# A change to a kernel

A Trainium2 kernel in Tile. Each change is traced through the code before it is run; then its result is given, and at the end why.

## The inputs

From the reference program:

~~~python
D_MODEL = 1024
BATCH = 1
SEQ = 1024
DEPTH = 1
DEC_BATCH = 8
DEC_SEQ = 1
PAST_LEN = 8192
PAGE_SIZE = 128
N_META = 16
D_MIX = D_MODEL
HG_WIDTH = D_MIX // 2
HG_HEAD_DIM = 128
HG_HEADS = HG_WIDTH // HG_HEAD_DIM
HG_CHUNK = 64
SSM_WIDTH = D_MIX - HG_WIDTH
SSM_HEAD_DIM = 64
SSM_HEADS = SSM_WIDTH // SSM_HEAD_DIM
SSM_GROUPS = 2
SSM_STATE = 128
SSM_CHUNK = 128
CONV_WIDTH = 4
CONV_DIM = SSM_WIDTH + 2 * SSM_GROUPS * SSM_STATE
D_FF = 2816
D_IN_PROJ = 4 * HG_WIDTH + SSM_WIDTH + CONV_DIM + SSM_HEADS
SPLITS = (HG_WIDTH, 2 * HG_WIDTH, 3 * HG_WIDTH, 4 * HG_WIDTH,
          4 * HG_WIDTH + SSM_WIDTH, 4 * HG_WIDTH + SSM_WIDTH + CONV_DIM)
EPS = 1e-6
kernel_name = 'hymba_hgrn2_mamba2_macaron_step'
_drawn_inputs = setup_inputs
def setup_inputs(seed: int = 0) -> dict:
    key = jax.random.key(seed)
    ks = jax.random.split(key, 32)
    f32 = jnp.float32
    def nrm(k, shape, scale):
        return scale * jax.random.normal(k, shape, f32)
    L = DEPTH
    dt0 = jnp.exp(jax.random.uniform(ks[20], (L, SSM_HEADS), f32, math.log(1e-3), math.log(1e-1)))
    return {
        'x_prompt': nrm(ks[0], (BATCH, SEQ, D_MODEL), 1.0),
        'x_sample': nrm(ks[1], (DEC_BATCH, DEC_SEQ, D_MODEL), 1.0),
        'state_hgrn': nrm(ks[2], (L, DEC_BATCH, HG_HEADS, HG_HEAD_DIM, HG_HEAD_DIM), 0.3),
        'state_ssm': nrm(ks[3], (L, DEC_BATCH, SSM_HEADS, SSM_HEAD_DIM, SSM_STATE), 0.1),
        'state_conv': nrm(ks[4], (L, DEC_BATCH, CONV_WIDTH - 1, CONV_DIM), 1.0),
        'meta_tokens': nrm(ks[5], (N_META, D_MODEL), 1.0),
        'lb_logits': nrm(ks[6], (L + 1, HG_WIDTH), 0.5),
        'norm_ffn1': 1.0 + nrm(ks[7], (L, D_MODEL), 0.02),
        'w_ffn1_gate': nrm(ks[8], (L, D_MODEL, D_FF), D_MODEL ** -0.5),
        'w_ffn1_up': nrm(ks[9], (L, D_MODEL, D_FF), D_MODEL ** -0.5),
        'w_ffn1_down': nrm(ks[10], (L, D_FF, D_MODEL), D_FF ** -0.5),
        'norm_mix': 1.0 + nrm(ks[11], (L, D_MODEL), 0.02),
        'w_in': nrm(ks[12], (L, D_MODEL, D_IN_PROJ), D_MODEL ** -0.5),
        'hg_norm': 1.0 + nrm(ks[13], (L, HG_WIDTH), 0.02),
        'conv_w': nrm(ks[14], (L, CONV_WIDTH, CONV_DIM), CONV_WIDTH ** -0.5),
        'conv_b': nrm(ks[15], (L, CONV_DIM), 0.01),
        'dt_bias': dt0 + jnp.log(-jnp.expm1(-dt0)),
        'a_log': jnp.log(jax.random.uniform(ks[21], (L, SSM_HEADS), f32, 1.0, 16.0)),
        'd_skip': 1.0 + nrm(ks[16], (L, SSM_HEADS), 0.1),
        'ssm_norm': 1.0 + nrm(ks[17], (L, SSM_WIDTH), 0.02),
        'w_out': nrm(ks[18], (L, D_MIX, D_MODEL), D_MIX ** -0.5),
        'norm_ffn2': 1.0 + nrm(ks[19], (L, D_MODEL), 0.02),
        'w_ffn2_gate': nrm(ks[22], (L, D_MODEL, D_FF), D_MODEL ** -0.5),
        'w_ffn2_up': nrm(ks[23], (L, D_MODEL, D_FF), D_MODEL ** -0.5),
        'w_ffn2_down': nrm(ks[24], (L, D_FF, D_MODEL), D_FF ** -0.5),
        'norm_final': 1.0 + nrm(ks[25], (D_MODEL,), 0.02),
    }
def setup_inputs(seed=0):
    import zlib
    import numpy as np
    out = dict(_drawn_inputs(seed))
    spreads = {}
    factors = {'norm_ffn1': 4.262,
     'hg_norm': 8.0,
     'conv_b': 4.043,
     'ssm_norm': 5.452,
     'norm_ffn2': 8.0,
     'norm_final': 2.804}
    for name, (base, spread) in spreads.items():
        noise = np.random.default_rng([zlib.crc32(name.encode()), seed]).standard_normal(out[name].shape)
        drawn = base * np.exp(spread * noise) if base else spread * noise
        out[name] = __import__('jax').numpy.asarray(drawn.astype(out[name].dtype))
    for name, factor in factors.items():
        out[name] = (out[name] * factor).astype(out[name].dtype)
    return out
~~~

## The kernel

This version passes the check below. Parts that the changes do not touch are left out, as marked.

~~~python
import math
from contextlib import ExitStack
import concourse.bass as bass
import concourse.tile as tile
from concourse import mybir
from concourse.masks import make_identity
from concourse._compat import with_exitstack
F32 = mybir.dt.float32
F32R = mybir.dt.float32r
U8 = mybir.dt.uint8
AF = mybir.ActivationFunctionType
ALU = mybir.AluOpType
PSUM = bass.MemoryType.PSUM
DRAM = bass.MemoryType.DRAM
P = 128
D = 1024
KT = D // P
NM = 16
SEQ = 1024
TP = NM + SEQ
NS = 8
T = TP + NS
DFF = 2816
EPS = 1e-6
Q = T // 4
CHUNKS = [(0, 350), (350, 350), (700, 348)]
CW = 350
SW = 1056
# ... lines 29 to 34 left out
class Pack:
    def __init__(self, K, tag="s"):
        self.K = K
        self.tag = tag
        self.left = 0
    def tile(self, shape, dt=F32):
        n = 1
        for s in shape[1:]:
            n *= s
        if n > self.left:
            self.cur = self.K.slot(self.tag)
            self.left = SW
        t = self.cur[: shape[0], SW - self.left : SW - self.left + n]
        self.left -= n
        if len(shape) == 3:
            t = t.rearrange("p (a b) -> p a b", a=shape[1])
        elif len(shape) == 4:
            t = t.rearrange("p (a b c) -> p a b c", a=shape[1], b=shape[2])
        return t
class Core:
    def __init__(self, ctx, tc):
        self.nc = tc.nc
        self.tc = tc
        ent = ctx.enter_context
        self.const = ent(tc.tile_pool(name="const", bufs=1))
# ... lines 60 to 70 stand in the diff
    def slot(self, tag, w=SW, dt=F32):
        t = self.big.tile([P, SW], dt, tag=tag, name=self.uid(tag), bufs=SLOTS[tag])
        return t[:, :w]
    def t(self, w=CW):
        t = self.tmp.tile([P, 2 * Q], F32, tag="t", name=self.uid("t"), bufs=9)
        return t[:, :w]
# ... lines 77 to 84 stand in the diff
        return Pack(self, tag)
    def ws(self, dt=F32R):
        return self.wsp.tile([P, 1024], dt, tag="ws", name=self.uid("ws"))
    def weights(self, ap):
        n, c = 512 // ap.shape[-1], ap.shape[-1]
        out = []
        for part in [ap[:, b] for b in range(ap.shape[1])] if len(ap.shape) == 4 else [ap[:, k : k + n] for k in range(0, ap.shape[1], n)]:
            raw = self.raw()
            self.nc.sync.dma_start(raw.rearrange("p (k c) -> p k c", k=n), part)
            out.append(self.split_w(raw))
        return [[t[:, 512 * i + k * c : 512 * i + k * c + c] for t in out for k in range(n)] for i in range(2)]
    def split_w(self, raw, t=None):
        t = self.ws() if t is None else t
        w = raw.shape[1]
        self.split(raw, t[:, :w], t[:, 512 : 512 + w])
        return t
    def split(self, src, hi, lo):
        self.nc.scalar.copy(hi, src)
        self.nc.vector.tensor_sub(lo, src, hi.bitcast(F32))
    def mm3(self, ps, whi, wlo, xhi, xlo, first, last, more=False):
        mm = self.nc.tensor.matmul
        mm(ps, whi, xhi, start=first, stop=False, skip_group_check=more)
        mm(ps, whi, xlo, start=False, stop=False, skip_group_check=more)
        mm(ps, wlo, xhi, start=False, stop=last, skip_group_check=more)
    def rstd(self, out, ps, w, after=None):
        nc = self.nc
        if after is not None:
            with self.tc.issue_after(after.ins):
# ... lines 113 to 117 left out
        nc.scalar.activation(q, ps, AF.Ln, bias=self.eps)
        nc.scalar.activation(r, q, AF.Exp, scale=-0.5, bias=self.lna)
        nc.vector.scalar_tensor_tensor(q, r, -1.0, r, ALU.mult, ALU.mult)
        nc.vector.scalar_tensor_tensor(q, ps, EPS, q, ALU.add, ALU.mult)
        nc.vector.scalar_tensor_tensor(out, q, 3.0 * 2.0 ** (-2.0 / 3.0), r, ALU.add, ALU.mult)
def rstd_wide(K, v, r, after):
    nc = K.nc
    with K.tc.issue_after(after.ins):
        ld = nc.scalar.preload_act_table_set("natural_log_exp_and_others")
    with K.tc.issue_after(ld.ins):
        parts = [(v[:, s : s + T // 2], r[:, s : s + T // 2]) for s in (0, T // 2)]
        for vp, rp in parts:
            nc.scalar.activation(rp, vp, AF.Ln)
        for vp, rp in parts:
            nc.scalar.activation(rp, rp, AF.Exp, scale=-0.5, bias=K.lna)
        nc.vector.tensor_mul(v, v, r)
        nc.vector.scalar_tensor_tensor(v, v, -1.0, r, ALU.mult, ALU.mult)
        nc.vector.scalar_tensor_tensor(r, v, 3.0 * 2.0 ** (-2.0 / 3.0), r, ALU.add, ALU.mult)
class Norm:
    def __init__(self, K, h):
        self.K, self.h = K, h
        self.rt = {}
        self.sq = {}
    def r(self, q):
        return self.rt[q // 2][:, (q % 2) * Q : (q % 2) * Q + Q]
    def add(self, k, q):
        K = self.K
        hs = self.h[k][:, q * Q : q * Q + Q]
        if k == 0:
            self.sq[q] = K.t(Q)
            self.an = K.nc.scalar.activation(self.sq[q], hs, AF.Square)
        else:
            t = K.t(Q)
            self.an = K.nc.scalar.activation(t, hs, AF.Square)
            K.nc.gpsimd.tensor_add(self.sq[q], self.sq[q], t)
    def end(self, q, table=True):
        K = self.K
        if q % 2 == 0:
            self.rt[q // 2] = K.t(2 * Q)
        ps = K.psm()
        K.nc.tensor.matmul(ps[:, :Q], K.ones[D], self.sq[q], start=True, stop=True)
        K.rstd(self.r(q), ps[:, :Q], Q, self.an if table else None)
def new_x(K):
    K.xhi, K.xlo = ([K.slot("u", T, F32R) for k in range(KT)] for i in range(2))
def plain_x(K, norm, wcol, q):
    cs = slice(q * Q, q * Q + Q)
    xn = {}
    def job(k):
        if k < KT:
            xn[k] = K.t(Q)
            K.nc.vector.scalar_tensor_tensor(xn[k], norm.h[k][:, cs], wcol[:, k : k + 1], norm.r(q), ALU.mult, ALU.mult)
            K.nc.scalar.copy(K.xhi[k][:, cs], xn[k])
        if k > 0:
            K.nc.vector.tensor_sub(K.xlo[k - 1][:, cs], xn[k - 1], K.xhi[k - 1][:, cs].bitcast(F32))
    return [lambda k=k: job(k) for k in range(KT + 1)]
ORDER = (1, 6, 2, 5, 7, 3, 4)
class Blocks:
    def __init__(self, K, half):
        self.K, self.half = K, half
        self.b, self.op = {}, {}
    def scaled(self, norm, wcol):
        for p, k0, n in ((1, 0, 0), (7, 0, 1), (2, 4, 0), (3, 4, 1)):
            q = 2 * self.half + n
            self.b[p] = self.K.slot("u", T)
            for k in range(4):
                self.K.nc.vector.scalar_tensor_tensor(self.b[p][:, k * Q : k * Q + Q], norm.h[k0 + k][:, q * Q : q * Q + Q], wcol[:, k0 + k : k0 + k + 1], norm.r(q), ALU.mult, ALU.mult)
    def sums(self):
        K, b = self.K, self.b
        nc = K.nc
        for p, x, y in ((5, 7, 1), (6, 3, 5), (7, 3, 7), (4, 2, 6)):
            if p not in b:
                b[p] = K.slot("u", T)
            nc.vector.tensor_sub(b[p], b[x], b[y])
    def split(self, p):
        K = self.K
        self.op[p] = K.slot("u", T, F32R), K.slot("u", T, F32R)
        K.split(self.b[p], *self.op[p])
def proj(K, wh, wl, evac, chunks=(0, 1, 2)):
    for c in chunks:
        c0, w = CHUNKS[c]
        ps = K.psum()[:, :w]
        for k in range(KT):
            K.mm3(ps, wh[k], wl[k], K.xhi[k][:, c0 : c0 + w], K.xlo[k][:, c0 : c0 + w], k == 0, k == KT - 1)
        evac(c0, w, ps)
def proj_first(K, units):
    for c in range(3):
        for wh, wl, evac in units:
            proj(K, wh, wl, evac, (c,))
class Steps:
    def __init__(self):
        self.steps = []
        self.at = {}
    def before(self, i, fn):
        self.at.setdefault(max(i, 0), []).append(fn)
    def add(self, mm, post=None):
        self.steps.append((mm, post))
    def run(self):
        for i, (mm, post) in enumerate(self.steps):
            for fn in self.at.pop(i, ()):
                fn()
            mm()
            if post:
                post()
# ... lines 221 to 405 stand in the diff
    nc = K.nc
    cst = K.const
    K.ident = cst.tile([P, P], F32, name="ident")
    make_identity(nc, K.ident)
    K.ones = {}
    for n in (1, D):
        K.ones[n] = cst.tile([P, P], F32, name=f"ones{n}")
        nc.vector.memset(K.ones[n], 1.0 / n)
    K.eps = cst.tile([P, 1], F32, name="eps")
    nc.vector.memset(K.eps, EPS)
    K.lna = cst.tile([P, 1], F32, name="lna")
    nc.vector.memset(K.lna, -math.log(2.0) / 3.0)
def parameters(K, a):
# ... lines 419 to 427 left out
    ps = K.psm()
    nc.tensor.transpose(ps[:, :n], prm[:n, :], K.ident[:n, :n])
    K.col = K.const.tile([P, n], F32, name="col")
    nc.vector.tensor_copy(K.col, ps[:, :n])
    K.pc = {name: K.col[:, o : o + r] for name, (o, r) in off.items()}
def constants_mix(K, a):
    nc = K.nc
    cst = K.const
    K.st = K.pack()
    K.tri = cst.tile([P, P], F32, name="tri")
    nc.gpsimd.affine_select(K.tri, K.ones[1], pattern=[[1, P]], compare_op=ALU.is_ge, fill=0.0, base=0, channel_multiplier=-1)
    K.mid = cst.tile([P, P], U8, name="mid")
    nc.gpsimd.tensor_copy(K.mid, K.ident)
    K.mask = {}
    for m in LEVELS[:5]:
        nb = 64 // m
        f = K.sml.tile([P, 64], F32, tag="mf", name=K.uid("mf"))
        fv = f.rearrange("p (b i) -> p b i", i=m)
        on = K.ones[1][:, :64].rearrange("p (b i) -> p b i", i=m)
        nc.gpsimd.affine_select(fv, on, pattern=[[-2 * m, nb], [0, m]], compare_op=ALU.is_ge, fill=0.0, base=0, channel_multiplier=1)
# ... lines 448 to 450 left out
        K.mask[m] = u
    l0, l1 = K.pc["lb_logits"][:, 0:4], K.pc["lb_logits"][:, 4:8]
    e = K.st.tile([P, 12])
# ... lines 454 to 459 left out
    K.lb = cst.tile([P, 4], F32, name="lb")
    K.oml = cst.tile([P, 4], F32, name="oml")
    nc.vector.tensor_mul(K.lb, e[:, 0:4], e[:, 8:12])
    nc.vector.tensor_scalar(K.oml, K.lb, -1.0, 1.0, ALU.mult, ALU.add)
    K.dtb = K.st.tile([P, 8])
    nc.sync.dma_start(K.dtb, a["dt_bias"].to_broadcast([P, 8]))
    K.an = K.st.tile([P, 8])
# ... lines 467 to 469 left out
    K.dcol = K.st.tile([P, 4])
    for hf in range(2):
        nc.sync.dma_start(K.dcol[64 * hf : 64 * hf + 64, :], a["d_skip"].rearrange("l (j f) -> f l j", f=2)[hf].to_broadcast([64, 4]))
    K.sel16 = cst.tile([16, 8], F32, name="sel16")
    s2 = K.sml.tile([16, 8], F32, tag="s2", name="s2", bufs=1)
# ... lines 475 to 477 left out
def token_rows(i, meta, prompt, sample):
    if i == 0:
        return [(0, NM, meta), (NM, P - NM, prompt[0 : P - NM, :])] if meta is not None else [(NM, P - NM, prompt[0 : P - NM, :])]
# ... lines 481 to 484 left out
class Input:
    def __init__(self, K, a, wcol, ops):
        self.K, self.wcol, self.ops = K, wcol, ops
        nc = K.nc
        meta, prompt, sample = a["meta_tokens"], a["x_prompt"][0], a["x_sample"].rearrange("b s d -> (b s) d")
        self.x, self.xs, self.n = [], {}, []
        for i in range(9):
            xt = K.slot("s" if i < 8 else "u", w=D)
            n = 0
            for r0, nr, src in token_rows(i, meta, prompt, sample):
                (nc.scalar if i % 2 else nc.sync).dma_start(xt[r0 : r0 + nr], src)
                n = r0 + nr
            self.x.append(xt)
            self.n.append(n)
        self.st = K.sml.tile([P, 3, 9], F32, tag="st0", name="st0", bufs=1)
        nc.vector.memset(self.st, 1.0)
        self.d = K.dram.tile([D, T], F32, name="xT")
    def norm(self, tiles):
        nc = self.K.nc
        for i in tiles:
            n = self.n[i]
            self.xs[i] = self.K.slot("u", w=D)
# ... lines 507 to 513 left out
    def place(self, i):
        K = self.K
        nc = K.nc
        n = self.n[i]
        for b in range(2):
# ... lines 519 to 522 left out
            for q in range(4):
                c0, c1 = max(P * i, q * Q), min(P * i + n, q * Q + Q)
                if c0 < c1:
# ... lines 526 to 528 left out
                    dst = blk[p].rearrange("p (k t) -> p k t", k=4)[:, :, c0 - q * Q : c1 - q * Q]
# ... lines 530 to 532 left out
        K = self.K
# ... lines 534 to 551 left out
def ssm_project(K, a, o):
# ... lines 553 to 563 left out
        ps = K.psum()
# ... lines 565 to 570 left out
    ps = K.psm()
# ... lines 572 to 575 left out
    K.xs = []
    def unit(k):
        rt = K.slot("u", w=T + 3)
        nc.gpsimd.memset(rt[:, 0:3], 0.0)
        left = [3]
# ... lines 581 to 604 left out
    proj_first(K, [unit(k) for k in range(3)])
# ... lines 606 to 610 left out
def ssm_decay(K, dtT):
    nc = K.nc
    ps = K.psm()
# ... lines 614 to 616 left out
    st = K.st
    def small(name):
        return st.tile([P, 80])
    K.dt = small("dt")
# ... lines 621 to 643 left out
    K.da = da
# ... lines 645 to 649 left out
    K.cum = small("cum")
# ... lines 651 to 653 left out
    last = small("last")
    nc.vector.tensor_copy(last[:, 0:72], pc_[:, 128:200])
    K.wdec = small("wdec")
# ... lines 657 to 660 left out
    K.ecl = small("ecl")
# ... lines 662 to 666 left out
    K.cumd = K.dram.tile([72, P], F32, name="cumd")
    nc.sync.dma_start(K.cumd, ct)
def ssm_scan(K, a, o):
    nc = K.nc
    st = K.st
# ... lines 672 to 675 left out
    for c, (t0, n) in enumerate(CT):
# ... lines 677 to 681 left out
        cs = slice(t0, t0 + n)
# ... lines 683 to 706 left out
        py = K.psm()
# ... lines 708 to 721 left out
        ps = K.psm()
# ... lines 723 to 737 left out
    K.y = xs
def ssm_samples(K, a, o):
# ... lines 740 to 746 left out
    st = K.pack()
# ... lines 748 to 795 left out
        def ev(c0, w, ps, y=K.y[i]):
# ... lines 797 to 803 left out
def ssm_norm(K, g, tag):
# ... lines 805 to 810 left out
    for c0, w in CHUNKS:
        cs = slice(c0, c0 + w)
        ps = K.psm()[:, :w]
# ... lines 814 to 819 left out
def hgrn_project(K, a, hd, which, jobs=3):
# ... lines 821 to 830 left out
        nc.scalar.activation(k, ps, AF.Sigmoid, scale=-1.0)
# ... lines 832 to 839 left out
    def load(x):
        ahead.append(K.weights(wv[:, :, cols[x] + hd * P : cols[x] + hd * P + P]))
# ... lines 842 to 853 left out
def hgrn_scan(K, a, o, hd, u):
# ... lines 855 to 857 left out
        return K.sml.tile([r, w], F32, tag=tag, name=K.uid(tag), bufs=1)
# ... lines 859 to 861 left out
    for half in range(2):
        ps = K.psm()
# ... lines 864 to 867 left out
    ps = K.psm()
# ... lines 869 to 874 left out
    qs = small("qs", P, 24)
    for i, src in enumerate((q, f, kg)):
# ... lines 877 to 886 left out
    for half in range(2):
        ps = K.psm()
        for i in range(4):
            cs = slice(512 * half + P * i, 512 * half + P * (i + 1))
# ... lines 891 to 895 left out
    for li, m in enumerate(LEVELS):
        nb = 64 // m
        w = TP if m < 16 else 1024
        ps = K.psm()
# ... lines 900 to 923 left out
        fn = fp.tile([P, n])
# ... lines 925 to 930 left out
    for half in range(2):
        ps = K.psm()
# ... lines 933 to 936 left out
    ps = K.psm()
# ... lines 938 to 941 left out
    for part in range(3):
        pu = K.psm()
        cc = range(4 * part, min(4 * part + 4, NC))
        for c in cc:
            i = c - 4 * part
            lk, lv = (kt[:, P * c : P * c + P], vt[:, P * c : P * c + P]) if c < 8 else (kt8, vt8)
            nc.tensor.matmul(pu[:, i * P : (i + 1) * P], lk, lv, start=True, stop=True)
        for c in cc:
            i = c - 4 * part
            dst = ss[:, c] if c < 8 else s9
            if c == 0:
                nc.vector.tensor_copy(dst, pu[:, 0:P])
            else:
                fc = fe[:, c : c + 1] if c < 8 else f16[:, 64:65]
                nc.vector.scalar_tensor_tensor(dst, ss[:, c - 1], fc, pu[:, i * P : (i + 1) * P], ALU.mult, ALU.add)
    nc.sync.dma_start(o["hgrn_prompt"][0, 0, hd], s9)
    pieces = []
    for half in range(2):
        po = K.psm()
        for i in range(4):
            c = 4 * half + i
# ... lines 963 to 966 left out
        pieces.append((po, 512 * half, 512))
    po8 = K.psm()
    nc.tensor.matmul(po8[:, 0:16], vt8, p8, start=True, stop=False)
    nc.tensor.matmul(po8[:, 0:16], ss[:, 7], qf[:, 1024:TP], start=False, stop=True)
    def samples(b0):
        sb = K.raw().rearrange("p (b v) -> p b v", b=4)
        vb = K.raw().rearrange("p (b v) -> p b v", b=4)
        nc.sync.dma_start(sb, a["state_hgrn"][0, b0 : b0 + 4, hd].rearrange("b k v -> k b v"))
        nc.sync.dma_start(vb, vd[b0 : b0 + 4].partition_broadcast(P))
        nc.gpsimd.tensor_mul(sb, sb, qs[:, 8 + b0 : 12 + b0, None].broadcast_to([P, 4, P]))
        nc.gpsimd.tensor_mul(vb, vb, qs[:, 16 + b0 : 20 + b0, None].broadcast_to([P, 4, P]))
        nc.gpsimd.tensor_add(sb, sb, vb)
        for i in range(4):
            b = b0 + i
            nc.tensor.matmul(po8[:, 16 + b : 17 + b], sb[:, i], qs[:, b : b + 1], start=True, stop=True)
        nc.sync.dma_start(o["hgrn_sample"][0, b0 : b0 + 4, hd].rearrange("b k v -> k b v"), sb)
    K.jobs += [lambda: samples(0), lambda: samples(4)]
    pieces.append((po8, 1024, 24))
    return pieces
def hgrn_out(K, hd, pieces, g, tag):
    nc = K.nc
    v, r = K.slot(tag, w=T), K.slot(tag, w=T)
    for ps, c0, w in pieces:
        cs = slice(c0, c0 + w)
        nc.scalar.activation(v[:, cs], ps[:, :w], AF.Square)
        nc.vector.scalar_tensor_tensor(g[:, cs], ps[:, :w], K.pc["hg_norm"][:, hd : hd + 1], g[:, cs], ALU.mult, ALU.mult)
    for ps, c0, w in pieces:
        cs = slice(c0, c0 + w)
        pr = K.psm()
        nc.tensor.matmul(pr[:, :w], K.ones[1], v[:, cs], start=True, stop=True)
        an = nc.scalar.activation(v[:, cs], pr[:, :w], AF.Identity, scale=1.0 / P, bias=K.eps)
    rstd_wide(K, v, r, an)
    nc.vector.tensor_mul(g, g, r)
def out_proj(K, a, h, part, ops, half, after=None):
    wv = a["w_out"][0].rearrange("(b s k p) c -> s p b k c", p=P, s=2, b=2)[part]
    for u in range(4):
        wh, wl = K.weights(wv[:, :, :, u * 256 : (u + 1) * 256])
        for ot in (2 * u, 2 * u + 1):
            os_ = slice((ot % 2) * P, (ot % 2) * P + P)
            for q in (2 * half, 2 * half + 1):
                cs = slice(q * Q, q * Q + Q)
                ps = K.psum()[:, :Q]
                for k in range(4):
                    hi, lo = ops[k]
                    K.mm3(ps, wh[k][:, os_], wl[k][:, os_], hi[:, cs], lo[:, cs], k == 0, k == 3)
                K.nc.vector.tensor_add(h[ot][:, cs], h[ot][:, cs], ps)
                if after:
                    after(ot, q)
def final(K, a, o, h, nf, yt, i):
    nc = K.nc
    t0, n = P * i, min(P, T - P * i)
    pss = []
    st = K.sml.tile([P, 4], F32, tag="ssq", name=K.uid("ssq"))
    for b in range(2):
        ps = K.psm()
        for k in range(4):
            nc.tensor.transpose(ps[:n, k * P : (k + 1) * P], h[4 * b + k][:, t0 : t0 + n], K.ident)
        nc.scalar.activation(yt[:n, 512 * b : 512 * b + 512], ps[:n], AF.Square, accum_out=st[:n, b : b + 1])
        pss.append(ps)
    nc.vector.tensor_add(st[:n, 0:1], st[:n, 0:1], st[:n, 1:2])
    token_rstd(K, st[:n, 0:1], st[:n, 2:3], st[:n, 3:4])
    for b in range(2):
        qs = slice(512 * b, 512 * b + 512)
        nc.vector.scalar_tensor_tensor(yt[:n, qs], pss[b][:n], st[:n, 2:3], nf[:n, qs], ALU.mult, ALU.mult)
    for r0, nr, dst in token_rows(i, None, o["y_prompt"][0], o["y_sample"].rearrange("b s d -> (b s) d")):
        nc.sync.dma_start(dst, yt[r0 : r0 + nr])
@with_exitstack
def body(ctx, tc, a, o):
    nc = tc.nc
    K = Core(ctx, tc)
    constants(K, a)
    parameters(K, a)
    wn1, wnm, wn2 = K.pc["norm_ffn1"], K.pc["norm_mix"], K.pc["norm_ffn2"]
    hsp = K.dram.tile([D, T], F32, name="hspill")
    ops = [Blocks(K, i) for i in range(2)]
    x = Input(K, a, wn1, ops)
    for tiles in (range(5), range(5, 9)):
        x.norm(tiles)
        for i in tiles:
            x.place(i)
# ... lines 1047 to 1057 stand in the diff
            jobs.extend(plain_x(K, nm, wnm, q))
        jobs = []
        def some(n):
# ... lines 1061 to 1074 stand in the diff
    def spill(i, t):
        nc.sync.dma_start(md[i * P : (i + 1) * P, :], t)
    ssm_project(K, a, o)
    K.jobs = ssm_samples(K, a, o)
    ssm_scan(K, a, o)
    nc.sync.dma_start(o["conv_sample"][0, :, 0:2, :], a["state_conv"][0, :, 1:3, :])
    kept = []
    for hd in range(NH):
        u = hgrn_project(K, a, hd, "qfv")
        pieces = hgrn_scan(K, a, o, hd, u)
        if hd == 0:
            ssm_gate(K, a, 0)
            ssm_norm(K, 0, "s")
            for i in range(2):
                spill(2 + i, K.y[i])
        u.update(hgrn_project(K, a, hd, "g"))
        hgrn_out(K, hd, pieces, u["g"], "s" if hd < 3 else "u")
        if hd < 2:
            spill(hd, u["g"])
        else:
            kept.append(u["g"])
    ssm_gate(K, a, 1)
    kept += K.y[2:]
    opa = [(K.xhi[i], K.xlo[i]) for i in range(4)]
    for c0, w in CHUNKS:
        cs = slice(c0, c0 + w)
        for i, (hi, lo) in enumerate(opa):
            t = K.t(w)
            nc.sync.dma_start(t, md[i * P : (i + 1) * P, cs])
            K.split(t, hi[:, cs], lo[:, cs])
    ssm_norm(K, 1, "u")
    h = []
    for k in range(KT):
        t = K.slot("s", T)
        nc.sync.dma_start(t, hsp[k * P : (k + 1) * P, :])
        h.append(t)
    out_proj(K, a, h, 0, opa, 0)
    opb = []
    for t in kept:
        hi, lo = K.slot("u", T, F32R), K.slot("u", T, F32R)
# ... lines 1115 to 1124 stand in the diff
            nf2.end(q)
            if q == 1:
                keep2(0)
    out_proj(K, a, h, 1, opb, 0, after2)
    out_proj(K, a, h, 0, opa, 1)
    out_proj(K, a, h, 1, opb, 1, after2)
    ops2 = [Blocks(K, i) for i in range(2)]
    def blocks2(half):
        if half:
# ... lines 1134 to 1151 stand in the diff
    "a_log", "d_skip", "ssm_norm", "w_out", "norm_ffn2", "w_ffn2_gate", "w_ffn2_up", "w_ffn2_down", "norm_final",
]
_OUTS = [
    ("y_prompt", (1, SEQ, D)),
    ("y_sample", (NS, 1, D)),
    ("hgrn_prompt", (1, 1, NH, P, P)),
    ("ssm_prompt", (1, 1, 8, 64, P)),
    ("conv_prompt", (1, 1, 3, D)),
    ("hgrn_sample", (1, NS, NH, P, P)),
    ("ssm_sample", (1, NS, 8, 64, P)),
    ("conv_sample", (1, NS, 3, D)),
]
def kernel(**inputs):
    import numpy as _np
# ... lines 1166 to 1174 left out
    for i, (name, shape) in enumerate(_OUTS):
# ... lines 1176 to 1180 left out
~~~

## The check

Each version is built for the chip and then run in the instruction-level simulator with its race detector on. The run must end, and the outputs must be finite and agree with the reference within bounds. A version can fail by a data race, a semaphore race, a deadlock, NaN or inf, wrong values, a read of memory that it has not written, or a refusal by the build. The simulator fills memory that was never written with NaN and refuses most reads of bytes that still belong to an earlier tile. Tile gives a tile its slot at its first write; tiles of one tag take their slots in the order in which the code first writes them, while other ready work may be reordered; a deadlock over slots is found when the kernel is built.

## Change 1, to the kernel above

~~~diff
--- before.py
+++ after.py
@@ -60,11 +60,12 @@
         self.wsp = ent(tc.tile_pool(name="wsp", bufs=6))
         self.tmp = ent(tc.tile_pool(name="tmp", bufs=2))
         self.sml = ent(tc.tile_pool(name="sml", bufs=2))
-        self.acc = ent(tc.tile_pool(name="acc", bufs=4, space=PSUM))
+        self.acc = ent(tc.tile_pool(name="acc", bufs=2, space=PSUM))
         self.mis = ent(tc.tile_pool(name="mis", bufs=4, space=PSUM))
         self.dram = ent(tc.tile_pool(name="dr", bufs=1, space=DRAM))
         self.big = ent(tc.tile_pool(name="big", bufs=1))
         self.n = 0
+        self.half = None
     def uid(self, s):
         self.n += 1
         return f"{s}_{self.n}"
@@ -77,8 +78,16 @@
     def raw(self, w=512):
         t = self.tmp.tile([P, 512], F32, tag="r", name=self.uid("r"), bufs=8)
         return t[:, :w]
+    def psum2(self):
+        self.half = None
+        return self.acc.tile([P, 2, 512], F32, tag="acc", name=self.uid("acc"))
     def psum(self):
-        return self.acc.tile([P, 512], F32, tag="acc", name=self.uid("acc"))
+        if self.half is None:
+            t = self.psum2()
+            self.half = t
+            return t[:, 0]
+        t, self.half = self.half, None
+        return t[:, 1]
     def psm(self):
         return self.mis.tile([P, 512], F32, tag="mis", name=self.uid("mis"))
     def pack(self, tag="s"):
@@ -221,185 +230,260 @@
         for i in sorted(self.at):
             for fn in self.at[i]:
                 fn()
-def pair(K, S, wg, wu, f, ops, first=None):
-    nc = K.nc
-    fs = slice(f * P, f * P + P)
-    s0 = len(S.steps)
-    w, raw, ps, tm, gu, hid = {}, {}, {}, {}, {}, []
-    def load(p, src, k0):
-        raw[p] = K.raw()
-        nc.sync.dma_start(raw[p].rearrange("p (k c) -> p k c", k=4), src[:, k0 : k0 + 4, fs])
+def left(K, S, s0, srcs, n, at, spare=None):
+    nc = K.nc
+    raw, w = {}, {}
+    def load(p, src):
+        raw[p] = K.raw(n * P)
+        nc.sync.dma_start(raw[p].rearrange("p (k c) -> p k c", k=n), src)
     def sum_(p, x, y, op):
         if p not in raw:
-            raw[p] = K.raw()
+            raw[p] = K.raw(n * P)
         nc.vector.tensor_tensor(raw[p], raw[x], raw[y], op)
-    def split(p):
-        w[p] = K.split_w(raw[p])
-    loads = [lambda: load(1, wg, 0), lambda: load(7, wu, 0), lambda: load(4, wu, 4), lambda: load(2, wg, 4)]
+    def split(i, p):
+        w[p] = K.split_w(raw[p], spare() if spare and i == 6 else None)
+    loads = [lambda p=p, src=src: load(p, src) for p, src in zip((1, 7, 4, 2), srcs)]
     sums = [
         lambda: sum_(5, 7, 4, ALU.add),
         lambda: sum_(6, 5, 1, ALU.subtract),
         lambda: sum_(7, 1, 7, ALU.subtract),
         lambda: sum_(3, 2, 6, ALU.subtract),
     ]
-    if first:
-        order, blocks, between = first
-        for fn in loads:
+    splits = [lambda i=i, p=p: split(i, p) for i, p in enumerate(ORDER)]
+    if at:
+        for fns, ds in zip((loads, sums, splits), at):
+            for fn, d in zip(fns, ds):
+                S.before(s0 + d, fn)
+        return w
+    return w, loads, sums, splits
+LEADS = (-10, -10, -9, -9), (-7, -7, -6, -5), [2 * i - 4 for i in range(7)]
+def product(K, ps, w, op, n, first, last):
+    for k in range(n):
+        ks = slice(k * Q, k * Q + Q)
+        wh, wl = (w[:, o + k * P : o + k * P + P] for o in (0, 512))
+        K.mm3(ps, wh, wl, op[0][:, ks], op[1][:, ks], first and k == 0, last and k == n - 1, not first)
+class Unit:
+    def __init__(self, K, w, ops, n, post):
+        self.K, self.w, self.ops, self.n, self.post = K, w, ops, n, post
+        self.ps = {}
+    def bank(self, p, cs, mis):
+        b = {2: 1, 3: 5, 4: 7}.get(p, p)
+        if (b, cs) not in self.ps:
+            K = self.K
+            if len(cs) == 2:
+                self.ps[b, cs] = K.psum2()[:, :, :Q]
+            else:
+                self.ps[b, cs] = (K.psm() if mis and b == 7 else K.psum())[:, None, :Q]
+        return self.ps[b, cs]
+    def step(self, S, p, c, cs, mis=False):
+        def mm():
+            new = p in (1, 6, 5, 7)
+            b = self.bank(p, cs, mis)
+            product(self.K, b[:, cs.index(c)], self.w[p], self.ops[c][p], self.n, new, True)
+        S.add(mm, (lambda: self.post(p, slice(cs[0], cs[-1] + 1), self.bank(p, cs, mis))) if c == cs[-1] else None)
+    def both(self, S):
+        for p in ORDER:
+            for c in range(2):
+                self.step(S, p, c, (0, 1))
+def halves(t):
+    return t.rearrange("p (c t) -> p c t", c=2)
+def pair(K, S, wg, wu, f, ops, hid, first=None):
+    nc = K.nc
+    fs = slice(f * P, f * P + P)
+    s0 = len(S.steps)
+    tm = {}
+    srcs = [wg[:, 0:4, fs], wu[:, 0:4, fs], wu[:, 4:8, fs], wg[:, 4:8, fs]]
+    def temp(n, cs):
+        if n not in tm:
+            tm[n] = halves(K.t(2 * Q))
+        return tm[n][:, cs]
+    def post(p, cs, b):
+        if p == 1:
+            nc.scalar.copy(temp("z", cs), b)
+        elif p == 6:
+            nc.vector.tensor_add(temp("v", cs), b, temp("z", cs))
+        elif p == 2:
+            nc.scalar.activation(temp("g0", cs), b, AF.Silu)
+        elif p == 5:
+            nc.vector.tensor_add(temp("x", cs), b, temp("v", cs))
+        elif p == 7:
+            nc.vector.tensor_add(temp("u1", cs), b, temp("x", cs))
+        elif p == 3:
+            nc.vector.tensor_add(temp("g1", cs), b, temp("v", cs))
+            nc.scalar.activation(temp("g1", cs), temp("g1", cs), AF.Silu)
+        else:
+            nc.vector.tensor_add(temp("u0", cs), b, temp("v", cs))
+            if "h" not in tm:
+                tm["h"] = True
+                hid.append(K.slot("s", T))
+            for n in range(2):
+                nc.vector.tensor_mul(halves(hid[0][:, n * 2 * Q : n * 2 * Q + 2 * Q])[:, cs], temp(f"g{n}", cs), temp(f"u{n}", cs))
+    if not first:
+        w = left(K, S, s0, srcs, 4, LEADS if f > 1 else (*LEADS[:2], [2 * i - 3 for i in range(7)]))
+        Unit(K, w, [o.op for o in ops], 4, post).both(S)
+        return
+    w, loads, sums, splits = left(K, S, s0, srcs, 4, None)
+    order, blocks, between = first
+    for fn in loads:
+        fn()
+    def weights():
+        for fn in sums + splits[:6]:
             fn()
-        def weights():
-            for fn in sums:
-                fn()
-            for p in ORDER[:6]:
-                split(p)
-        if order == "w":
-            weights()
-        blocks(0)
-        ops[0].sums()
-        for p in ORDER[:2] if order == "w" else ORDER:
-            ops[0].split(p)
-        if order == "x":
-            weights()
+    if order == "w":
+        weights()
+    blocks(0)
+    ops[0].sums()
+    for p in ORDER[:2] if order == "w" else ORDER:
+        ops[0].split(p)
+    if order == "x":
+        weights()
+    else:
+        for i, p in enumerate(ORDER[2:]):
+            S.before(s0 + i, lambda p=p: ops[0].split(p))
+    S.before(s0 + 4, lambda: blocks(1))
+    S.before(s0 + 4, ops[1].sums)
+    S.before(s0 + 6, between)
+    for i, p in enumerate(ORDER):
+        S.before(s0 + 6 + max(0, i - 1), lambda p=p: ops[1].split(p))
+    S.before(s0 + 9, splits[6])
+    unit = Unit(K, w, [o.op for o in ops], 4, post)
+    for ps_ in (ORDER[:6], ORDER[6:]):
+        for c in range(2):
+            for p in ps_:
+                unit.step(S, p, c, (c,), True)
+class Hidden:
+    GROUPS = (3, 4, 4)
+    def __init__(self, K):
+        self.K = K
+        self.d = {}
+        for g, n in enumerate(self.GROUPS):
+            for p in ORDER:
+                self.d[g, p] = K.dram.tile([P, 4, n, Q], F32, name=K.uid("hd"))
+        self.of = [(g, i) for g, n in enumerate(self.GROUPS) for i in range(n)]
+        self.n = 0
+    def jobs(self, S, i, hid, e0, e1):
+        K = self.K
+        nc = K.nc
+        g, j = self.of[i]
+        t, b = {}, {}
+        last = i == len(self.of) - 1
+        def block(n):
+            return hid[n // 2][0][:, n % 2 * 2 * Q : n % 2 * 2 * Q + 2 * Q]
+        def val(p):
+            return b[p] if p in b else block({1: 0, 12: 1, 2: 2, 3: 3}[p])
+        def sub(p, x, y):
+            s = {5: 0, 6: 0, 7: 1, 4: 1}[p]
+            if s not in t:
+                t[s] = K.slot("s", T)
+            o = (p in (6, 4)) * 2 * Q
+            b[p] = t[s][:, o : o + 2 * Q]
+            nc.vector.tensor_sub(b[p], val(x), val(y))
+        def split(p, w):
+            self.n += 1
+            st = K.slot("s" if last or self.n % 5 in (0, 2, 4) else "u", T, F32R)
+            hi, lo = st[:, : 2 * Q], st[:, 2 * Q :]
+            K.split(val(p), hi, lo)
+            S.before(w, lambda: nc.sync.dma_start(self.d[g, p][:, :, j, :], st.bitcast(F32).rearrange("p (a t) -> p a t", a=4)))
+        def at(i, fn, *args):
+            S.before(i, lambda: fn(*args))
+        at(e0 + 1, sub, 5, 12, 1)
+        for k, p in ((3, 1), (5, 5)):
+            at(e0 + k, split, p, e0 + k + 2)
+        ks = range(1, 9) if last else range(1, 17, 2)
+        for k, (fn, *args) in zip(ks, ((sub, 6, 3, 5), (split, 2), (sub, 7, 3, 12), (split, 3), (split, 6), (sub, 4, 2, 6), (split, 7), (split, 4))):
+            at(e1 + k, fn, *args, *((e1 + k + 2,) if fn is split else ()))
+    def load(self, S, g, s0, lead, tags):
+        K = self.K
+        n = self.GROUPS[g]
+        ops = [{}, {}]
+        def get(p, c, tag):
+            ops[c][p] = []
+            for part in range(2):
+                t = K.slot(tag, n * Q, F32R)
+                K.nc.sync.dma_start(t.bitcast(F32), self.d[g, p][:, 2 * part + c].rearrange("p n t -> p (n t)"))
+                ops[c][p].append(t)
+        for i, (p, c) in enumerate((p, c) for p in ORDER for c in range(2)):
+            S.before(s0 + i - min(lead, 13 + i if tags[i] == "u" else 99), lambda p=p, c=c, i=i: get(p, c, tags[i]))
+        return ops
+def down(K, S, wdv, n, f0, j, ops, src, dst=None, h=None, then=None):
+    nc = K.nc
+    s0 = len(S.steps)
+    srcs = [wdv[:, f0 + i : f0 + 2 * n : 2, (2 * j + o) * P : (2 * j + o) * P + P] for i, o in ((0, 0), (0, 1), (1, 1), (1, 0))]
+    last = h is not None and j == KT // 2 - 1
+    tm, hs = {}, []
+    def load_h():
+        for o in (2 * j, 2 * j + 1):
+            t = K.slot("u" if f0 == 0 and j == 0 else "s", T)
+            nc.sync.dma_start(t, src(o))
+            hs.append(t.rearrange("p (c n t) -> p c n t", c=2, n=2))
+            if h is not None:
+                h.append(t)
+    def store_h():
+        for i, t in enumerate(hs):
+            nc.sync.dma_start(dst(2 * j + i), t.rearrange("p c n t -> p (c n t)"))
+    def temp(n, cs):
+        if n not in tm:
+            tm[n] = halves(K.t(2 * Q))
+        return tm[n][:, cs]
+    def post(p, cs, b):
+        h11, h12, h21, h22 = (hs[i][:, cs, k] for i in range(2) for k in range(2))
+        def acc(t):
+            nc.vector.scalar_tensor_tensor(t, b, 0.5, t, ALU.mult, ALU.add)
+        if p == 1:
+            nc.scalar.activation(temp("z", cs), b, AF.Identity, scale=0.5)
+        elif p == 6:
+            nc.vector.scalar_tensor_tensor(temp("v", cs), b, 0.5, temp("z", cs), ALU.mult, ALU.add)
+        elif p == 2:
+            acc(h11)
+            v = temp("v", cs)
+            nc.vector.tensor_add(h12, h12, v)
+            nc.vector.tensor_add(hs[1][:, cs], hs[1][:, cs], v[:, :, None, :].broadcast_to([P, cs.stop - cs.start, 2, Q]))
         else:
-            for i, p in enumerate(ORDER[2:]):
-                S.before(s0 + i, lambda p=p: ops[0].split(p))
-        S.before(s0 + 4, lambda: blocks(1))
-        S.before(s0 + 4, ops[1].sums)
-        S.before(s0 + 6, between)
-        for i, p in enumerate(ORDER):
-            S.before(s0 + 6 + max(0, i - 1), lambda p=p: ops[1].split(p))
-        S.before(s0 + 9, lambda: split(4))
+            acc({5: h22, 7: h22, 3: h12, 4: h21}[p])
+        if p == 4 and then:
+            then(2 * j, cs)
+    S.before(s0 - 4, load_h)
+    if last:
+        at = [-12, -12, -11, -11], (-9, -9, -8, -7), [-6, -5, -4, -3, -2, 0, 2]
     else:
-        for fn, d in zip(loads, (-10, -10, -9, -9)):
-            S.before(s0 + d, fn)
-        for fn, d in zip(sums, (-7, -7, -6, -5)):
-            S.before(s0 + d, fn)
-        for i, p in enumerate(ORDER):
-            S.before(s0 + 2 * i - (4 if f > 1 else 3), lambda p=p: split(p))
-    def product(p, c):
-        if p in (1, 6, 5, 7):
-            ps[p, c] = K.psum()[:, :Q]
-        more = p in (2, 3, 4)
-        if more:
-            ps[p, c] = ps[{2: 1, 3: 5, 4: 7}[p], c]
-        wp = w[p]
-        hi, lo = ops[c].op[p]
-        for k in range(4):
-            K.mm3(ps[p, c], wp[:, k * P : k * P + P], wp[:, 512 + k * P : 512 + k * P + P], hi[:, k * Q : k * Q + Q], lo[:, k * Q : k * Q + Q], not more and k == 0, k == 3, more)
-    def temp(n, c):
-        if n not in tm:
-            tm[n] = K.t(2 * Q)
-        return tm[n][:, c * Q : c * Q + Q]
-    def out(i, q):
-        if (i, q // 2) not in gu:
-            gu[i, q // 2] = K.t(2 * Q)
-        return gu[i, q // 2][:, (q % 2) * Q : (q % 2) * Q + Q]
-    def post(p, c):
-        b = ps[p, c]
-        if p == 1:
-            nc.scalar.copy(temp("z", c), b)
-        elif p == 6:
-            nc.vector.tensor_add(temp("v", c), b, temp("z", c))
-        elif p == 2:
-            nc.scalar.activation(out(0, 2 * c), b, AF.Silu)
-        elif p == 5:
-            nc.vector.tensor_add(temp("x", c), b, temp("v", c))
-        elif p == 7:
-            nc.vector.tensor_add(out(1, 2 * c + 1), b, temp("x", c))
-        elif p == 3:
-            g = out(0, 2 * c + 1)
-            nc.vector.tensor_add(g, b, temp("v", c))
-            nc.scalar.activation(g, g, AF.Silu)
-        else:
-            nc.vector.tensor_add(out(1, 2 * c), b, temp("v", c))
-            cs = slice(2 * c * Q, 2 * c * Q + 2 * Q)
-            if c == 0:
-                hid.extend(K.slot("s" if f % 5 else "u", T, F32R) for i in range(2))
-            g, u = gu[0, c], gu[1, c]
-            nc.vector.tensor_mul(g, g, u)
-            K.split(g, hid[0][:, cs], hid[1][:, cs])
-    for p, c in [(p, c) for ps_ in (ORDER[:6], ORDER[6:]) for c in range(2) for p in ps_] if first else [(p, c) for p in ORDER for c in range(2)]:
-        S.add(lambda p=p, c=c: product(p, c), lambda p=p, c=c: post(p, c))
-    return hid
-def down(K, S, wdv, hids, f0, src, hd, last=None):
-    nc = K.nc
-    n = len(hids)
-    s0 = len(S.steps)
-    raw, w, hs = {}, {}, {}
-    def load(o):
-        raw[o] = K.raw(n * P)
-        nc.sync.dma_start(raw[o].rearrange("p (f c) -> p f c", f=n), wdv[:, f0 : f0 + n, o * P : o * P + P])
-    def split(o):
-        w[o] = K.split_w(raw[o], K.slot("u", 1024, F32R) if last is not None and o >= 4 else None)
-    def load_h(o, half):
-        if last is None:
-            hs[o, half] = K.t(2 * Q)
-        else:
-            if o == len(last):
-                last.append(K.slot("u", T))
-            hs[o, half] = last[o][:, half * 2 * Q : half * 2 * Q + 2 * Q]
-        nc.sync.dma_start(hs[o, half], src(o, half))
-    def chunk(o, q, ps):
-        for i, (hi, lo) in enumerate(hids):
-            ws = w[o]
-            qs = slice(q * Q, q * Q + Q)
-            K.mm3(ps, ws[:, i * P : i * P + P], ws[:, 512 + i * P : 512 + i * P + P], hi[:, qs], lo[:, qs], i == 0, i == n - 1)
-    def evac(o, q, ps):
-        t = hs[o, q // 2][:, (q % 2) * Q : (q % 2) * Q + Q]
-        nc.vector.scalar_tensor_tensor(t, ps, 0.5, t, ALU.mult, ALU.add)
-        if last is None and q % 2:
-            nc.sync.dma_start(hd[o][q // 2], hs[o, q // 2])
-    def add(o, q, then=None):
-        box = []
-        def mm():
-            box.append(K.psm()[:, :Q])
-            chunk(o, q, box[0])
-        def post():
-            evac(o, q, box[0])
-            if then:
-                then(o, q)
-        S.add(mm, post)
-    if last is None:
-        lead = 4 if n > 2 else 8
-        for o in range(KT):
-            for half in range(2):
-                S.before(s0 + 4 * o + 2 * half - lead - 2, lambda o=o, half=half: load_h(o, half))
-            S.before(s0 + 4 * o - 2 * lead, lambda o=o: load(o))
-            S.before(s0 + 4 * o - lead, lambda o=o: split(o))
-            for q in range(4):
-                add(o, q)
-        return None
-    for o in range(KT):
-        S.before(s0 + o - 9, lambda o=o: load(o))
-        S.before(s0 + o - 4, lambda o=o: split(o))
-        for half in range(2):
-            S.before(s0 + o - 2 + 8 * half, lambda o=o, half=half: load_h(o, half))
-    return add
+        at = LEADS
+    w = left(K, S, s0, srcs, n, at, (lambda: K.slot("u", 1024, F32R)) if last else None)
+    unit = Unit(K, w, ops, n, post)
+    if last:
+        for c in range(2):
+            for p in ORDER:
+                unit.step(S, p, c, (c,))
+    else:
+        unit.both(S)
+    if dst:
+        S.before(len(S.steps) + 2, store_h)
 def ffn(K, wg, wu, wd, ops, src, first, after):
     NF = DFF // P
     wgv = wg.rearrange("(k p) c -> p k c", p=P)
     wuv = wu.rearrange("(k p) c -> p k c", p=P)
     wdv = wd.rearrange("(f p) c -> p f c", p=P)
     E = mybir.EngineType
-    hd = [[K.dram.tile([P, 2 * Q], F32, name=K.uid("hd")) for half in range(2)] for o in range(KT)]
-    def kept(o, half):
-        return hd[o][half]
+    hd = [K.dram.tile([P, T], F32, name=K.uid("hd")) for o in range(KT)]
     with K.tc.manual_schedule(engines={E.PE, E.DVE, E.Activation, E.SP}):
         S = Steps()
-        hids, f0, due = [], 0, []
-        for f in range(NF):
-            hids.append(pair(K, S, wgv, wuv, f, ops, first if f == 0 else None))
-            if due:
-                hs, g0 = due.pop()
-                down(K, S, wdv, hs, g0, kept if g0 else src, hd)
-            if f % 4 == 2 and f < NF - 1:
-                due.append((hids, f0))
-                hids, f0 = [], f + 1
+        hidden = Hidden(K)
+        for i in range(NF // 2):
+            hid, e = [], []
+            for f in (2 * i, 2 * i + 1):
+                hid.append([])
+                pair(K, S, wgv, wuv, f, ops, hid[-1], first if f == 0 else None)
+                e.append(len(S.steps))
+            hidden.jobs(S, i, hid, *e)
         h = []
-        add = down(K, S, wdv, hids, f0, kept, hd, h)
-        then = after(S, h)
-        for q in range(4):
-            for o in range(KT):
-                add(o, q, then)
+        f0 = 0
+        for g, n in enumerate(Hidden.GROUPS):
+            s0 = len(S.steps)
+            end = g == len(Hidden.GROUPS) - 1
+            gops = hidden.load(S, g, s0, (13, 14, 16)[g], ["u"] * 12 + ["s" if g == 1 else "u"] * 2)
+            then = after(S, h, s0 + 14 * 3 + 7, s0 + 14 * 4) if end else None
+            for j in range(KT // 2):
+                down(K, S, wdv, n, f0, j, gops, (lambda o: hd[o]) if g else src, None if end else lambda o: hd[o], h if end else None, then)
+            f0 += 2 * n
         S.run()
     return h
 def constants(K, a):
@@ -1047,11 +1131,10 @@
     def keep1():
         for i in range(9):
             x.keep(i)
-    def from1(o, half):
-        return x.d[o * P : (o + 1) * P, half * 2 * Q : half * 2 * Q + 2 * Q]
-    def after1(S, h):
+    def from1(o):
+        return x.d[o * P : (o + 1) * P, :]
+    def after1(S, h, e0, e1):
         nm = Norm(K, h)
-        last = len(S.steps) + 4 * KT
         def x_mix(q):
             if q == 0:
                 new_x(K)
@@ -1061,14 +1144,26 @@
             for _ in range(n):
                 if jobs:
                     jobs.pop(0)()
-        for q in range(4):
-            e = len(S.steps) + (q + 1) * KT
-            S.before(e + 2 if q < 3 else last, lambda q=q: nm.end(q))
-            S.before(e + 4 if q < 3 else last, lambda q=q: x_mix(q))
-            for i in range(4, 12):
-                S.before(e + i if q < 3 else last, lambda: some(2))
-        S.before(last, lambda: [nc.sync.dma_start(hsp[k * P : (k + 1) * P, :], h[k]) for k in range(KT)])
-        return nm.add
+        def spill(half):
+            cs = slice(half * 2 * Q, half * 2 * Q + 2 * Q)
+            for k in range(KT):
+                nc.sync.dma_start(hsp[k * P : (k + 1) * P, cs], h[k][:, cs])
+        for q in range(2):
+            S.before(e0 + 2, lambda q=q: nm.end(q))
+            S.before(e0 + 3, lambda q=q: x_mix(q))
+        S.before(e0 + 3, lambda: spill(0))
+        for i in range(3, 7):
+            S.before(e0 + i, lambda: some(3))
+        for q in (2, 3):
+            S.before(e1, lambda q=q: nm.end(q))
+            S.before(e1, lambda q=q: x_mix(q))
+        S.before(e1, lambda: some(99))
+        S.before(e1, lambda: spill(1))
+        def then(k, cs):
+            for q in range(2 * cs.start, 2 * cs.stop):
+                nm.add(k, q)
+                nm.add(k + 1, q)
+        return then
     ffn(K, a["w_ffn1_gate"][0], a["w_ffn1_up"][0], a["w_ffn1_down"][0], ops, from1, ("w", lambda half: None, keep1), after1)
     constants_mix(K, a)
     md = K.dram.tile([D // 2, T], F32, name="mspill")
@@ -1115,10 +1210,11 @@
         K.split(t, hi, lo)
         opb.append((hi, lo))
     nf2 = Norm(K, h)
-    hd2 = [[K.dram.tile([P, 2 * Q], F32, name=K.uid("hd")) for half in range(2)] for k in range(KT)]
+    hd2 = [K.dram.tile([P, T], F32, name=K.uid("hd")) for k in range(KT)]
     def keep2(half):
         for k in range(KT):
-            nc.sync.dma_start(hd2[k][half], h[k][:, half * 2 * Q : half * 2 * Q + 2 * Q])
+            cs = slice(half * 2 * Q, half * 2 * Q + 2 * Q)
+            nc.sync.dma_start(hd2[k][:, cs], h[k][:, cs])
     def after2(k, q):
         nf2.add(k, q)
         if k == KT - 1 and q < 2:
@@ -1134,18 +1230,16 @@
             nf2.end(2)
             nf2.end(3)
         ops2[half].scaled(nf2, wn2)
-    def after3(S, h):
-        n0 = len(S.steps)
+    def after3(S, h, e0, e1):
         nf = []
         def norm_w():
             nf.append(K.slot("u", D))
             nc.sync.dma_start(nf[0], a["norm_final"][None, :].to_broadcast([P, D]))
-        S.before(n0, norm_w)
-        for q, tiles in enumerate(((0, 1), (2, 3), (4, 5), (6, 7, 8))):
-            for j, i in enumerate(tiles):
-                S.before(n0 + KT * q + KT + 2 + 3 * j if q < 3 else n0 + 4 * KT, lambda i=i: final(K, a, o, h, nf[0], K.slot("u", D), i))
+        S.before(e0, norm_w)
+        for i in range(9):
+            S.before(e0 + 2 + i if i < 4 else e1, lambda i=i: final(K, a, o, h, nf[0], K.slot("u", D), i))
         return None
-    ffn(K, a["w_ffn2_gate"][0], a["w_ffn2_up"][0], a["w_ffn2_down"][0], ops2, lambda o, half: hd2[o][half], ("x", blocks2, lambda: keep2(1)), after3)
+    ffn(K, a["w_ffn2_gate"][0], a["w_ffn2_up"][0], a["w_ffn2_down"][0], ops2, lambda o: hd2[o], ("x", blocks2, lambda: keep2(1)), after3)
 _INS = [
     "x_prompt", "x_sample", "state_hgrn", "state_ssm", "state_conv", "meta_tokens", "lb_logits", "norm_ffn1",
     "w_ffn1_gate", "w_ffn1_up", "w_ffn1_down", "norm_mix", "w_in", "hg_norm", "conv_w", "conv_b", "dt_bias",
~~~

### Trace

1. The diff, in order.
- `acc` goes from 4 tiles of one bank to 2 tiles; `K.half` is added.
- `psum2()` makes a [128, 2, 512] tile. `psum()` hands out its halves in turn.
- `pair` is split into `left` (weights, tags `r` and `ws`), `product`, `Unit` and `post`. `hid` becomes one `s` slot per f.
- `Hidden` is new. It forms seven blocks of the hidden values, splits them, stores them in DRAM `d[g, p]` and loads them again into `u`/`s` slots.
- `down` becomes a seven-product scheme over groups of 3, 4 and 4 f-pairs. `hd` becomes one [P, T] tile per row block.
- `ffn` first runs all pairs, then all downs. `after1`, `after3`, `from1` and `keep2` are adapted.

2. PSUM space. Two tiles of 2 x 2048 B per partition fill 4 banks, and `mis` fills 4 more, which gives 8 of 8. Each `b[:, cs.index(c)]` starts a bank and holds Q = 262 fp32, so one matmul stays in one bank.

3. Can two `acc` tiles deadlock? In `both`, p=1 takes A and p=6 takes B. B is free after post 6 and A after post 2. Then 5 and 7 take both, with 3 and 4 accumulating onto them. Post 3 frees the first before the next unit's p=1, and post 4 frees the second before its p=6. At most two are live. In the first pair, `psum()` gives t0 = (1c0, 6c0), t1 = (5c0, 1c1) and t2 = (6c1, 5c1); t0 ends at 2c0, before t2 is written. p=7 goes to `psm`, with two held out of four. In the last down, t0 = (1, 6) and t1 = (5, 7), repeated for c=1. No cycle.

4. Does accumulation lose its base? `new = p in (1, 6, 5, 7)` sets start only there. The Trainium skill's PSUM page says that a first matmul clears bits over its whole bank. The two halves are separate banks, so p=6's start cannot clear p=1's bits before p=2 adds. Holds.

5. Algebra of `down`. v = 0.5(P1+P6). Post 2 adds 0.5(P1+P2) to h11, and v to h12, h21 and h22. Post 5 and post 7 add P5 and P7 to h22; post 3 adds P5+P3 to h12; post 4 adds P7+P4 to h21. These are the sums of the old `pair`: g1 = P5+P3+v, u1 = P7+P5+v, u0 = P7+P4+v. The weights (i, o) = (0,0), (0,1), (1,1), (1,0) map to 1, 7, 4, 2 as wg-low, wu-low, wu-high, wg-high did.

6. Algebra of `Hidden`. `block` maps 1, 12, 2, 3 to hid0/n0, hid0/n1, hid1/n0, hid1/n1. The subs 5=12-1, 6=3-5, 7=3-12, 4=2-6 match `Blocks.sums`. `st` holds hi c0, hi c1, lo c0, lo c1; the load reads index `2 * part + c`. `f0 + i : f0 + 2 * n : 2` picks n rows, the evens for hid0 and the odds for hid1. The layout "(c n t)" matches q = 2c+n. Correct.

7. Are stores made before loads? In the last pair-of-f the final split is at e1+8 and its store at e1+10. Group 2 is loaded from s0-13, that is e1+112-13 = e1+99. The stores registered during `run` fall on later steps, all before the tail, so the snapshot `sorted(self.at)` misses none. `store_h` of group 0, j=3 runs at s0+2 of group 1; its reader runs at s0+42-4 = s0+38.

8. `u` slots. `SLOTS` is left out, so its total is not visible. The old code held 28 operands plus the two tiles of an `f % 5 == 0` hidden, so at least 30 existed.
- Group 0: load i runs at s0-13+i, just after step s0-14+i freed the same operand. That holds 28, and j=0's `load_h` makes 30.
- Group 1: i=0 and i=1 both run at -13: 28-2+4 = 30, then level. Its last two pairs go to `s`, leaving 24.
- Group 2: i=0 to 3 run at -13: 24-2+8 = 30, then level, ending at 28.
- The spare weight of the last unit comes at s0+2, after 4 are freed. `new_x` at e0+3 finds 8 operands and 1 weight, and 16 more make 25.
- The u-tagged `st` tiles have n % 5 of 1 or 3, so they are never adjacent. The last one before group 0 is stored at s0-17.

9. `s` slots. `Input` takes eight before any work, so at least 8 is the supported figure. The jobs hold two hid, two t and about two st, so 6. At the start of group 1: hs of j=3 (2), hs of j=0 (2), operands (4) = 8. At s0+10 of group 1: 4+2+2 = 8. Before group 2: 4+2+2 = 8. The last group's h is 8, with all else freed. Each peak fits exactly.

10. `r` (8) and `ws` (6) in the last unit. At -9: two old raws, four loads, two sums = 8. At -7: 1+4+3 = 8. For `ws`: at -3, two old and four new = 6; at -2, 1+5; at 0, six new. The seventh uses the `u` spare. Fits.

11. Tag `t` (9). ffn2's first pair at s0+4 has z, v, g0, x, sq2, sq3, then q, r, rt: at most 9, with sq2 read before rstd; the helper lines of `rstd` are left out but unchanged. In `after1` at e0+2: sq0 to sq3, v, rt0 and the two temporaries give 8, as z ended at e0+1.

12. Are h halves read too early? `end(0)`, `end(1)` and `spill(0)` come from e0+2 on, after c=0's p=4 at e0-1. `final` for tiles 0 to 3 reads tokens below 512, under 2Q = 524. Tiles 4 to 8 wait for e1. `keep2(0)` and `keep2(1)` fill both halves of `hd2` before `down` reads them.

13. Operand legality. Vector instructions read one PSUM input, and [P, 2, 262] crosses two banks; the Trainium skill's advanced-details page allows reading several banks with one instruction. The reload goes through `t.bitcast(F32)`, so the DMA from SP casts nothing; the skill's DMA page restricts casts to GpSimd. The bits are those already rounded by `K.split`. Whether the builder demands a rounding producer for a float32r operand is not shown, and this remains the one open risk.

14. Weighing. Every traced value and slot count closes, several of them exactly at the limit, which leaves a deadlock only if a left-out size is smaller than the old code implies. The riskiest new access is the reloaded operand tile, closed by `i - min(lead, 13 + i ...)`, which places each load where steps 8 and 9 count a free slot for it. The forecast is a pass.

Verdict before the run: it passes the check (chance of passing: 77 in 100).

### Result

The version passed the check. It also gave the right result on a Trainium2 chip.

## Why change 1 passed

A near version deadlocked:

~~~text
DeadlockException: Deadlock detected!
Tile acc_2070_15183 (needed by I-15184, InstMatmult from kernel.py::113) is waiting for a slot of tag 'acc' of pool 'acc' (bufs=2); all of that tag's slots are held by acc_2056_15063, acc_2066_15151.
If the tiles on a line above must be live at the same time, raise bufs= for their tag or give some of them another tag.
  line 1269, in kernel: with _tile.TileContext(nc) as tc:
~~~

From that version to this one:

~~~diff
--- before.py
+++ after.py
@@ -80,9 +80,11 @@
         return t[:, :w]
     def psum2(self):
+        self.half = None
         return self.acc.tile([P, 2, 512], F32, tag="acc", name=self.uid("acc"))
     def psum(self):
         if self.half is None:
-            self.half = self.psum2()
-            return self.half[:, 0]
+            t = self.psum2()
+            self.half = t
+            return t[:, 0]
         t, self.half = self.half, None
         return t[:, 1]
~~~

The riskiest place is `psum()`, which keeps a spare half of a two-bank tile in `self.half`, beside `psum2()`, which takes whole tiles from the same two slots. `psum2` begins with `self.half = None`, so a spare half left by an odd number of `psum()` calls is dropped before paired work starts.

The near version lacks that line. Its rewritten `psum` does the same as before: `self.half = self.psum2()` also sets the half after the call. A stale half is therefore handed out by a later `psum()`, at the latest in the last `down`. Tile's release depends on all accessors, so the old tile keeps its slot until then.

The message says the rest: `acc_2070_15183` waits with `bufs=2`, and `acc_2056_15063` and `acc_2066_15151` hold both slots. Likely the first is a tile with a stale half, the second is the p=1 tile of a `both` unit, and the waiting one is its p=6 tile. The p=1 tile is freed only after p=2, which comes behind p=6 in `ORDER`. The message does not name these roles, and the odd call count lies partly in left-out lines.

The trace in hindsight. The forecast was right. Step 3 decided the slots of `acc`, but it did not test a half carried from earlier `psum()` calls and never used the reset in `psum2`. Its "t0 = (1c0, 6c0)" rests on no spare half at entry. The first pair makes six `psum()` calls, an even number, so a spare half was already there when the first pair of one `ffn` began. There the banks are 1c0 in the spare half, then (6c0, 5c0), (1c1, 6c1) and 5c1, and two slots still suffice.

So step 3's list of banks for the first pair is false in that `ffn`, though its conclusion holds. Step 5 leaves out the factor 0.5 that `acc` puts on P5, P7, P5+P3 and P7+P4. Steps 8 to 10 recount correctly: peaks of 30, 8, 8 and 6. Steps 8 and 9 infer the left-out `SLOTS` from the old code. The pass settles those slots and step 13's doubt whether the builder takes the reloaded float32r operand; the correct chip run is stated separately.

To carry over. When a change hands out halves of a pooled tile and also takes whole tiles from the same pool, carry the spare half across phases and check that it is dropped before whole-tile work: a later use of it keeps a slot held.
